# A change to a kernel

A Trainium2 kernel in Tile for eight cores. Each change is traced through the code before it is run; then its result is given, and at the end why.

## The inputs

From the reference program:

~~~python
D_MODEL = 1024
BATCH = 1
SEQ = 256
DEPTH = 2
GRID_W = 64
CTX_LEN = 256
EPS = 1e-6
N_MOD = 9
POOL_WIDTH = 256
POOL_WINDOWS = (2, 4, 8, 16)
POOL_GROUP = POOL_WIDTH // len(POOL_WINDOWS)
HYENA_WIDTH = 256
HYENA_ORDER = 2
HYENA_EMB_DIM = 33
HYENA_FILTER_ORDER = 64
HYENA_DECAY_TARGET = 1e-2
HYENA_FAST_DECAY_PCT = 0.3
HYENA_SLOW_DECAY_PCT = 1.5
HEAD_DIM = 64
N_Q_HEADS = 8
N_KV_HEADS = 2
GQA_GROUP = N_Q_HEADS // N_KV_HEADS
ATTN_WIDTH = N_Q_HEADS * HEAD_DIM
KV_WIDTH = N_KV_HEADS * HEAD_DIM
AXIS_DIM = HEAD_DIM // 2
ROPE_THETA = 10000.0
Q_BLOCK = 128
ATTN_SCALE = HEAD_DIM ** -0.5
HYENA_OFF = POOL_WIDTH
Q_OFF = HYENA_OFF + (HYENA_ORDER + 1) * HYENA_WIDTH
K_OFF = Q_OFF + ATTN_WIDTH
V_OFF = K_OFF + KV_WIDTH
IN_WIDTH = V_OFF + KV_WIDTH
MIX_WIDTH = POOL_WIDTH + HYENA_WIDTH + ATTN_WIDTH
D_FF = 2816
kernel_name = 'hymba_pool_hyena_gqa_prefix_dit_block'
~~~

The reference program's inputs, by name, type and shape, before any split over the cores:

~~~text
x: bfloat16 [1, 256, 1024]
c: bfloat16 [1, 1024]
ctx: bfloat16 [1, 256, 1024]
c_ctx: bfloat16 [1024]
norm_g: bfloat16 [2, 3, 1024]
w_mod: bfloat16 [2, 1024, 9216]
b_mod: bfloat16 [2, 9216]
ffn_w_gate: bfloat16 [2, 2, 1024, 2816]
ffn_w_up: bfloat16 [2, 2, 1024, 2816]
ffn_w_down: bfloat16 [2, 2, 2816, 1024]
w_in: bfloat16 [2, 1024, 1792]
w_out: bfloat16 [2, 1024, 1024]
pool_w: bfloat16 [2, 4, 64, 64]
pool_scale: bfloat16 [2, 256]
hyena_conv_w: bfloat16 [2, 3, 768]
hyena_conv_b: bfloat16 [2, 768]
hyena_f_w1: bfloat16 [2, 33, 64]
hyena_f_b1: bfloat16 [2, 64]
hyena_f_w2: bfloat16 [2, 64, 64]
hyena_f_b2: bfloat16 [2, 64]
hyena_f_w3: bfloat16 [2, 64, 1024]
hyena_sin_freq: bfloat16 [2, 2, 64]
hyena_bias: bfloat16 [2, 2, 256]
q_norm_g: bfloat16 [2, 64]
k_norm_g: bfloat16 [2, 64]
~~~

## The kernel

This version passes the check below.

~~~python
import math
import numpy as np
import concourse.bass as bass
from concourse import mybir
AX = ("core_a", "core_b", "hbm")
F16 = mybir.dt.float16
F32 = mybir.dt.float32
BF = mybir.dt.bfloat16
ACTF = mybir.ActivationFunctionType
ALU = mybir.AluOpType
AXL = mybir.AxisListType
GROUPS = [list(range(8))]
D, L, NL, DFF = 1024, 256, 2, 2816
FT = (128, 128, 96)
FF = 352
def input_shard_spec():
    return {
        "ffn_w_gate": (None, None, None, AX),
        "ffn_w_up": (None, None, None, AX),
        "ffn_w_down": (None, None, AX, None),
        "w_in": (None, AX, None),
    }
def _tables():
    t = np.arange(L, dtype=np.float64)
    f = np.arange(512)
    ang = lambda fr: 2 * np.pi * np.outer(t, fr) / 512.0
    re = lambda fr: np.cos(ang(np.asarray(fr)))
    im = lambda fr: -np.sin(ang(np.asarray(fr)))
    lo, hi = np.arange(128), np.arange(128, 256)
    im0z = im(lo)
    imn0 = im0z.copy()
    imn0[:, 0] = re([256])[:, 0]
    d0 = re(lo)
    d0[:, 0] = re([256])[:, 0]
    fwd = np.concatenate([re(lo), re(hi), imn0, im(hi), d0, im0z], axis=1)
    inv = np.concatenate([re(lo), re(hi), imn0, im(hi)], axis=1).T * (2.0 / 512)
    inv[0] *= 0.5
    inv[256] *= 0.5
    f32 = np.float32
    tl = np.linspace(0.0, 1.0, L).astype(f32)[:, None]
    bands = 16
    wa = (2.0 * math.pi * np.arange(L) / L).astype(f32)
    fr = np.linspace(1e-4, bands - 1, bands).astype(f32)
    a = wa[:, None] * fr[None]
    z = np.concatenate([tl, np.cos(a), -np.sin(a)], axis=-1)
    mx, mn = math.log(1e-2) / 0.3, math.log(1e-2) / 1.5
    deltas = np.linspace(mn, mx, 256).astype(f32)
    dec = np.exp(-tl * np.abs(deltas))
    dec2 = np.stack([dec, dec], axis=1).copy()
    dec2[0, 1] = 0.0
    pm = np.zeros((4, L, L))
    ti = np.arange(L)
    for gi, win in enumerate((2, 4, 8, 16)):
        l0 = np.clip(ti - win // 2, 0, L)
        h0 = np.clip(ti - win // 2 + win, 0, L)
        for q in range(L):
            pm[gi, l0[q]:h0[q], q] = 1.0 / (h0[q] - l0[q])
            pm[gi, q, q] -= 1.0
    rows = L // 64
    row = np.repeat(np.arange(rows), 64).astype(f32)
    col = np.tile(np.arange(64), rows).astype(f32)
    invf = 1.0 / (10000.0 ** (np.arange(0, 32, 2, dtype=f32) / 32))
    ar, ac = row[:, None] * invf, col[:, None] * invf
    an = np.concatenate([ar, ar, ac, ac], axis=-1)
    cos, sin = np.cos(an).T, np.sin(an).T
    cs = np.stack([np.concatenate([cos, cos]), np.concatenate([sin, sin])], axis=1)
    rt = np.zeros((128, 128))
    for b in (0, 64):
        for i in range(16):
            rt[b + 16 + i, b + i] = -1
            rt[b + i, b + 16 + i] = 1
            rt[b + 48 + i, b + 32 + i] = -1
            rt[b + 32 + i, b + 48 + i] = 1
    blk = np.zeros((128, 128))
    blk[:64, :64] = 1
    blk[64:, 64:] = 1
    p0 = np.zeros((8, 32), np.float32)
    p0[1] = p0[4] = 1
    h = np.float16
    return dict(
        fwd=fwd.reshape(2, 128, 768).transpose(1, 0, 2).astype(h),
        inv=inv.reshape(4, 128, 256).transpose(1, 0, 2).astype(h),
        zT=z.T.astype(h),
        dec=dec2.reshape(2, 128, 2, 256).transpose(1, 0, 2, 3).astype(h),
        pm=pm.reshape(4, 2, 128, 256).transpose(0, 2, 1, 3).astype(h),
        cs=cs.astype(np.float32),
        misc=np.concatenate([np.eye(128), blk, rt], axis=1).astype(h),
        p0=p0,
    )
def kernel(tc, ins, outs):
    nc = tc.nc
    out = outs[0]
    T = {k: nc.inline_tensor(np.ascontiguousarray(v), name="tb_" + k) for k, v in _tables().items()}
    V, S, G, PE, SY = nc.vector, nc.scalar, nc.gpsimd, nc.tensor, nc.sync
    from contextlib import ExitStack
    es = ExitStack()
    with es:
        cp = es.enter_context(tc.sbuf_pool(name="const", bufs=1))
        wp = es.enter_context(tc.sbuf_pool(name="wts", bufs=1))
        ex = es.enter_context(tc.sbuf_pool(name="exch", bufs=1))
        wk = es.enter_context(tc.sbuf_pool(name="work", bufs=2))
        pgu = es.enter_context(tc.psum_pool(name="pgu", bufs=2))
        pdn = es.enter_context(tc.psum_pool(name="pdn", bufs=4))
        pms = es.enter_context(tc.psum_pool(name="pms", bufs=2))
        def warm(t, n):
            for _ in range(n):
                PE.matmul(t, onesh[:], fill[:], start=True, stop=True)
        def misc(shape, dt=F32, busy=0):
            t = pms.tile([128, 512], F32, name="ms")
            warm(t[:], busy)
            n = int(np.prod(shape[1:]))
            v = t[:shape[0], :]
            if dt != F32:
                v = v.bitcast(dt)
            v = v[:, :n]
            if len(shape) == 3:
                v = v.rearrange("p (a b) -> p a b", a=shape[1])
            if len(shape) == 4:
                v = v.rearrange("p (a b c) -> p a b c", a=shape[1], b=shape[2])
            return v
        def after(i, j, sync):
            kind = mybir.DependencyClass.Sync if sync else mybir.DependencyClass.NoSync
            tc.add_manual_dep(i.ins, j.ins.name, mybir.DependencyInfo(kind, mybir.DependencyReason.DATA), reason="order")
        flight = []
        depth = [3, 1]
        def bulk(o_, i_):
            if depth[1] == 2:
                n = o_.shape[0] // 2
                depth[1] = 1
                bulk(o_[:n], i_[:n])
                bulk(o_[n:], i_[n:])
                depth[1] = 2
                return
            d = SY.dma_start(out=o_, in_=i_)
            if len(flight) >= depth[0]:
                after(d, flight[-depth[0]], True)
            flight.append(d)
        crow = cp.tile([16, 128], BF, name="crow")
        SY.dma_start(out=crow[0:8, :], in_=ins["c"][0, :].rearrange("(k p) -> k p", p=128))
        SY.dma_start(out=crow[8:16, :], in_=ins["c_ctx"][:].rearrange("(k p) -> k p", p=128))
        mc = cp.tile([128, 384], F16, name="mc")
        S.dma_start(out=mc[:], in_=T["misc"][:])
        ident, blk1, rotT = mc[:, 0:128], mc[:, 128:256], mc[:, 256:384]
        xin = wp.tile([128, 4, D], BF, name="xin")
        S.dma_start(out=xin[:, 0:2, :], in_=ins["ctx"][0].rearrange("(a p) d -> p a d", p=128))
        grow = cp.tile([48, 128], BF, name="grow")
        S.dma_start(out=grow[:], in_=ins["norm_g"][:].rearrange("l i (k p) -> (l i k) p", p=128))
        brow = [cp.tile([72, 128], BF, name=f"brow{l}") for l in range(NL)]
        for l in range(NL):
            S.dma_start(out=brow[l][:], in_=ins["b_mod"][l].rearrange("(k p) -> k p", p=128))
        zT = cp.tile([33, 256], F16, name="zT")
        G.dma_start(out=zT[:], in_=T["zT"][:])
        w1 = cp.tile([33, 2, 64], BF, name="fw1")
        G.dma_start(out=w1[:], in_=ins["hyena_f_w1"][:].rearrange("l k c -> k l c"))
        frow = cp.tile([4, 128], BF, name="frow")
        G.dma_start(out=frow[0:1, :], in_=ins["hyena_f_b1"][:].rearrange("(a l) c -> a (l c)", a=1))
        G.dma_start(out=frow[1:2, :], in_=ins["hyena_f_b2"][:].rearrange("(a l) c -> a (l c)", a=1))
        G.dma_start(out=frow[2:4, :].rearrange("i (l c) -> i l c", l=2), in_=ins["hyena_sin_freq"][:].rearrange("l i c -> i l c"))
        w2 = cp.tile([128, 128], BF, name="fw2")
        V.memset(w2[:], 0.0)
        for l in range(NL):
            G.dma_start(out=w2[64 * l:64 * l + 64, 64 * l:64 * l + 64], in_=ins["hyena_f_w2"][l])
        pid = SY.partition_id()
        c32 = SY.snap(pid * 32)
        c64 = SY.snap(pid * 64)
        cgrp = SY.snap(pid // 2)
        wmod = {}
        def bulk1(o_, i_):
            n, depth[1] = depth[1], 1
            bulk(o_, i_)
            depth[1] = n
        def load_wmod(l, g):
            w = wp.tile([128, 8, 384], BF, name="wmod", bufs=2)
            off = SY.snap(pid * 384 + g * 3072)
            n = 2 * depth[1]
            kk = 8 // n
            for q in range(n):
                bulk1(w[:, kk * q:kk * q + kk], ins["w_mod"][l, 128 * kk * q:128 * kk * (q + 1), bass.ds(off, 384)].rearrange("(k p) c -> p k c", p=128))
            wmod[l, g] = w
        wts = {}
        def load_gu(l, i):
            wg = wp.tile([128, 8, FF], BF, name="wg", bufs=2)
            wu = wp.tile([128, 8, FF], BF, name="wu", bufs=2)
            nq = 2 * depth[1]
            kk = 8 // nq
            for w, n in ((wg, "ffn_w_gate"), (wu, "ffn_w_up")):
                for q in range(nq):
                    bulk1(w[:, kk * q:kk * q + kk], ins[n][l, i, 128 * kk * q:128 * kk * (q + 1)].rearrange("(k p) f -> p k f", p=128))
            wts[l, i] = [wg, wu]
        def load_dn(l, i):
            wd = wp.tile([128, 3, D], BF, name="wd", bufs=2)
            bulk1(wd[:, 0, :], ins["ffn_w_down"][l, i, 0:128, :])
            bulk1(wd[:, 1, :], ins["ffn_w_down"][l, i, 128:256, :])
            bulk1(wd[:96, 2, :], ins["ffn_w_down"][l, i, 256:352, :])
            wts[l, i].append(wd)
        wir = {}
        def load_win(l):
            wir[l] = wp.tile([128, 1792], BF, name="wir", bufs=1)
            for q in range(2):
                bulk1(wir[l][:, 896 * q:896 * q + 896], ins["w_in"][l][:, 896 * q:896 * q + 896])
        load_wmod(0, 0)
        load_gu(0, 0)
        bulk(xin[:, 2:4, :], ins["x"][0].rearrange("(a p) d -> p a d", p=128))
        load_dn(0, 0)
        load_win(0)
        load_wmod(0, 1)
        xown = cp.tile([64, D], BF, name="xown")
        SY.dma_start(out=xown[0:32, :], in_=ins["x"][0, bass.ds(c32, 32), :])
        SY.dma_start(out=xown[32:64, :], in_=ins["ctx"][0, bass.ds(c32, 32), :])
        w3 = cp.tile([128, 4, 32], BF, name="fw3")
        for l in range(NL):
            SY.dma_start(out=w3[64 * l:64 * l + 64], in_=ins["hyena_f_w3"][l].rearrange("k (o c) -> k o c", o=4)[:, :, bass.ds(c32, 32)])
        hb = cp.tile([1, 2, 2, 32], BF, name="hb")
        SY.dma_start(out=hb[:], in_=ins["hyena_bias"][:].rearrange("(a l) o c -> a l o c", a=1)[:, :, :, bass.ds(c32, 32)])
        dec = cp.tile([128, 2, 2, 32], F16, name="dec")
        SY.dma_start(out=dec[:], in_=T["dec"][:, :, :, bass.ds(c32, 32)])
        fwd = cp.tile([128, 2, 768], F16, name="fwd")
        bulk(fwd[:], T["fwd"][:])
        prow = cp.tile([12, 128], BF, name="prow")
        cwv = ins["hyena_conv_w"][:].rearrange("l t (j c) -> (l t) j c", j=3)
        SY.dma_start(out=prow[0:6, 32:128].rearrange("t (j c) -> t j c", j=3), in_=cwv[:, :, bass.ds(c32, 32)])
        cbv = ins["hyena_conv_b"][:].rearrange("l (j c) -> l j c", j=3)
        SY.dma_start(out=prow[6:8, 32:128].rearrange("t (j c) -> t j c", j=3), in_=cbv[:, :, bass.ds(c32, 32)])
        G.dma_start(out=prow[0:8, 0:32], in_=T["p0"][:])
        G.dma_start(out=prow[8:10, 0:64], in_=ins["q_norm_g"][:])
        G.dma_start(out=prow[8:10, 64:128], in_=ins["k_norm_g"][:])
        for hf in range(2):
            G.dma_start(out=prow[10:12, hf * 64:hf * 64 + 64], in_=ins["k_norm_g"][:])
        cs = cp.tile([128, 2, 256], F32, name="cs")
        bulk(cs[:], T["cs"][:])
        inv = cp.tile([128, 4, 256], F16, name="inv")
        bulk(inv[:], T["inv"][:])
        pmt = cp.tile([128, 2, 256], F16, name="pmt")
        SY.dma_start(out=pmt[:], in_=T["pm"][bass.ds(cgrp, 1)].rearrange("o p a t -> p (o a) t"))
        wo = wp.tile([128, 2, D], BF, name="wo")
        SY.dma_start(out=wo[32:64], in_=ins["w_out"][:, bass.ds(SY.snap(c32 + 256), 32), :].rearrange("l p d -> p l d"))
        SY.dma_start(out=wo[64:128], in_=ins["w_out"][:, bass.ds(SY.snap(c64 + 512), 64), :].rearrange("l p d -> p l d"))
        c64g = SY.snap(cgrp * 64)
        og = wp.tile([64, 2, D], BF, name="og")
        SY.dma_start(out=og[:], in_=ins["w_out"][:, bass.ds(c64g, 64), :].rearrange("l p d -> p l d"))
        pw = cp.tile([32, 2, 64], BF, name="pw")
        SY.dma_start(out=pw[:], in_=ins["pool_w"][:].rearrange("l g c d -> (g c) l d")[bass.ds(c32, 32)])
        psr = cp.tile([1, 2, 64], BF, name="psr")
        SY.dma_start(out=psr[:], in_=ins["pool_scale"][:].rearrange("(a l) c -> a l c", a=1)[:, :, bass.ds(c64g, 64)])
        depth[:] = [2, 2]
        load_wmod(0, 2)
        load_gu(0, 1)
        load_dn(0, 1)
        load_win(1)
        load_wmod(1, 0)
        load_gu(1, 0)
        load_dn(1, 0)
        load_wmod(1, 1)
        load_wmod(1, 2)
        load_gu(1, 1)
        load_dn(1, 1)
        identb = cp.tile([128, 128], BF, name="identb")
        V.tensor_copy(identb[:], ident)
        onesh = cp.tile([128, 128], F16, name="onesh")
        V.memset(onesh[:], 1.0)
        fill = cp.tile([128, 512], F16, name="fill")
        V.memset(fill[:], 1.0)
        epst = cp.tile([128, 1], F32, name="epst")
        V.memset(epst[:], 1e-6)
        a2a = {s: [ex.tile([128, 8, 256], F16, name=f"a2a{s}{i}") for i in range(1)] for s in "xc"}
        yb = {s: [ex.tile([128, 8, 256], F16, name=f"y{s}{i}") for i in range(2)] for s in "xc"}
        mdr = {(l, g): ex.tile([128, 24, 2], F32, name=f"mdr{l}{g}") for l in range(NL) for g in range(3)}
        wil = [ex.tile([128, 8, 320], BF, name=f"wil{l}") for l in range(NL)]
        fin = ex.tile([128, 8, 256], BF, name="fin")
        shared = [t[:] for s in "xc" for t in a2a[s] + yb[s]] + [t[:] for t in mdr.values()] + [t[:] for t in wil] + [fin[:]]
        NX = 6 + 2 + 10 + 9 + 2 + 5 + 8
        cc = es.enter_context(tc.collective(replica_groups=GROUPS, shared_outs=shared, sems=NX))
        semi = iter(cc.sems)
        def allgather(dst, src):
            sem = next(semi)
            inc = cc.remote_dma_broadcast_einops(dst, src, remote_sem=sem, repeat="R p f -> S p R f")
            cc.wait_inc(sem, 16, acquire=[dst])
        def alltoall(dst, src):
            sem = next(semi)
            cc.remote_dma_broadcast_einops(dst, src, remote_sem=sem, rearrange="R p S f -> S p R f")
            cc.wait_inc(sem, 16, acquire=[dst])
        one = cp.tile([128, 1], F32, name="one")
        V.memset(one[:], 1.0)
        def sigmoid(dst, src, n):
            r = [S.activation(dst, src, ACTF.Exp, scale=-1.0),
                 S.activation(dst, dst, ACTF.Ln, bias=one[:n]),
                 S.activation(dst, dst, ACTF.Exp, scale=-1.0)]
            return r
        pre0 = S.preload_act_table_set("natural_log_exp_and_others")
        csig = cp.tile([16, 128], F32, name="csig")
        tab6 = sigmoid(csig[:], crow[:], 16)
        after(tab6[0], pre0, False)
        csil = cp.tile([16, 128], F16, name="csil")
        V.tensor_tensor(csil[:], csig[:], crow[:], op=ALU.mult)
        def squares0(s):
            rsl = []
            for hf in (1, 0):
                ti = hf + (2 if s == "x" else 0)
                sq = wk.tile([128, 4, 256], F16, name="pT", bufs=1)[:].rearrange("p a b -> p (a b)") if hf else wk.tile([128, D], F16, name="sq0", bufs=1)[:]
                ss = cp.tile([128, 1], F32, name=f"ss0{s}{hf}")
                if hf == 0:
                    S.activation(sq, xin[:, ti, :], ACTF.Square, scale=1.0 / 32, accum_out=ss[:])
                else:
                    V.scalar_tensor_tensor(sq, xin[:, ti, :], 1.0 / 1024, xin[:, ti, :], op0=ALU.mult, op1=ALU.mult, accum_out=ss[:])
                rsl.append(ss)
            return rsl
        ss0 = {"c": squares0("c")}
        cps = misc([128, 16], F16)
        PE.transpose(cps, csil[:], ident[:16, :16])
        cT = cp.tile([128, 2, 8], F16, name="cT")
        V.tensor_copy(cT[:].rearrange("p s k -> p (s k)"), cps)
        mod = {}
        def mod_send(l, g):
            w = wmod[l, g]
            ps = misc([128, 3, 2])
            for i in range(3):
                for k in range(8):
                    PE.matmul(ps[:, i, :], w[:, k, i * 128:(i + 1) * 128], cT[:, :, k], start=(k == 0), stop=(k == 7))
            sb = wk.tile([128, 6], F32, name="modsb")
            V.tensor_copy(sb[:], ps.rearrange("p a b -> p (a b)"))
            r = mdr[l, g]
            allgather(r[:].rearrange("p (R i) s -> p R (i s)", R=8), sb[:])
        def mod_recv(l, g):
            r = mdr[l, g]
            m = cp.tile([128, 3, 8, 2], F32, name=f"mod{l}{g}")
            V.tensor_tensor(m[:].rearrange("p j m s -> p (j m) s"), r[:],
                            bT[l][:, g * 24:(g + 1) * 24].unsqueeze(2).broadcast_to([128, 24, 2]), op=ALU.add)
            a = cp.tile([128, 8, 2], F32, name=f"moda{l}{g}")
            V.scalar_tensor_tensor(a[:], m[:, 1], 1.0, gT[:, l * 3 + g, :].unsqueeze(2).broadcast_to([128, 8, 2]), op0=ALU.add, op1=ALU.mult)
            gt = cp.tile([128, 8, 2], F32, name=f"modg{l}{g}")
            G.tensor_scalar_mul(gt[:], m[:, 2], 1.0 if g == 1 else 0.5)
            mod[l, g] = (a[:], m[:, 0], gt[:])
        SI = {"x": 0, "c": 1}
        KA, KB = {}, {}
        hdn = {}
        def filter_net(i, part):
            if part == 0:
                if i == 0:
                    fps = misc([128, 4], BF)
                    PE.transpose(fps, frow[:], identb[:4, :4])
                    fT = cp.tile([128, 4], F32, name="fT")
                    V.tensor_copy(fT[:], fps)
                    hdn["T"] = fT
                fT = hdn["T"]
                ps = misc([128, 256])
                if i == 0:
                    PE.matmul(ps, w1[:].rearrange("k l c -> k (l c)"), zT[:], start=True, stop=True)
                else:
                    PE.matmul(ps, w2[:], hdn[0][:], start=True, stop=True)
                a = wk.tile([128, 256], F32, name="fa")
                V.tensor_scalar(a[:], ps, fT[:, i:i + 1], fT[:, 2 + i:3 + i], op0=ALU.add, op1=ALU.mult)
                kq = wk.tile([128, 256], F32, name="fk", bufs=1)
                V.tensor_scalar(kq[:], a[:], 1.0 / (2 * math.pi), 12582912.0, op0=ALU.mult, op1=ALU.add)
                V.tensor_scalar_add(kq[:], kq[:], -12582912.0)
                V.scalar_tensor_tensor(a[:], kq[:], -2 * math.pi, a[:], op0=ALU.mult, op1=ALU.add)
                V.tensor_scalar(a[:], a[:], 3.1415925, -3.1415925, op0=ALU.min, op1=ALU.max)
                hdn["a", i] = a
            if part == 1:
                if i == 0:
                    S.preload_act_table_set("silu_and_others")
                hn_ = cp.tile([128, 256], F16, name=f"fh{i}")
                S.activation(hn_[:], hdn["a", i][:], ACTF.Sin)
                hdn[i] = hn_
                if i == 1:
                    S.preload_act_table_set("natural_log_exp_and_others")
        pre6s = []
        t6 = S.activation
        def act6(o_, i_, f_, **kw):
            i = t6(o_, i_, f_, **kw)
            if pre6s:
                after(i, pre6s[-1], False)
            tab6.append(i)
            return i
        def prep_filter(l):
            hd = hdn[1][64 * l:64 * l + 64]
            kf = wk.tile([128, 2, 4, 32], F32, name="kf", bufs=1)
            ab = wk.tile([128, 2, 128], F16, name="kab", bufs=1)
            for tt in range(2):
                ps = misc([128, 2, 2, 32])
                PE.matmul(ps.rearrange("p a b c -> p (a b c)"), hd[:, tt * 128:(tt + 1) * 128],
                          w3[64 * l:64 * l + 64].rearrange("p a b -> p (a b)"), start=True, stop=True)
                for o in range(2):
                    V.tensor_tensor(kf[:, tt, 2 * o:2 * o + 2, :], ps[:, o], dec[:, tt], op=ALU.mult)
                S.activation(ab[:, tt, :], kf[:, tt].rearrange("p a b -> p (a b)"), ACTF.Abs)
            yield
            l1p = misc([128, 2, 2, 32])
            for tt in range(2):
                PE.matmul(l1p.rearrange("p a b c -> p (a b c)"), onesh[:], ab[:, tt, :], start=(tt == 0), stop=(tt == 1))
            l1s = wk.tile([128, 2, 32], F32, name="l1s", bufs=1)
            V.tensor_copy(l1s[:], l1p[:, :, 0, :])
            l1 = wk.tile([128, 2, 32], F32, name="l1", bufs=1)
            V.tensor_tensor(l1[:], l1p[:, :, 1, :], l1s[:], op=ALU.add)
            rl = wk.tile([128, 64], F32, name="rl", bufs=1)
            V.reciprocal(rl[:], l1[:].rearrange("p a b -> p (a b)"))
            Pt = wk.tile([128, 2, 2, 32], F16, name="Pt", bufs=1)
            Mt = wk.tile([128, 2, 2, 32], F16, name="Mt", bufs=1)
            kv = kf[:].rearrange("p t (o d) c -> p t o d c", d=2)
            for tt in range(2):
                V.tensor_tensor(Mt[:, tt], kv[:, tt, :, 0, :], kv[:, tt, :, 1, :], op=ALU.subtract)
            hl = wk.tile([1, 2, 32], F32, name="hl", bufs=1)
            V.tensor_tensor(hl[:], hb[:, l], l1[0:1], op=ALU.mult)
            V.tensor_tensor(kv[0:1, 0, :, 0, :], kv[0:1, 0, :, 0, :], hl[:], op=ALU.add)
            for tt in range(2):
                V.tensor_tensor(Pt[:, tt], kv[:, tt, :, 0, :], kv[:, tt, :, 1, :], op=ALU.add)
            yield
            ps = misc([128, 5, 64])
            for j, (src, col) in enumerate(((Pt, 0), (Pt, 1), (Pt, 4), (Mt, 5), (Mt, 3))):
                for tt in range(2):
                    PE.matmul(ps[:, j, :], fwd[:, tt, col * 128:(col + 1) * 128],
                              src[:, tt].rearrange("p a b -> p (a b)"), start=(tt == 0), stop=(tt == 1))
            ka = cp.tile([128, 2, 4, 32], F32, name=f"KA{l}")
            kb = cp.tile([128, 2, 4, 32], F32, name=f"KB{l}")
            rlv = rl[:].rearrange("p (o c) -> p o c", o=2)
            for i, j in enumerate((0, 1, 2, 1)):
                V.tensor_tensor(ka[:, :, i, :], ps[:, j, :].rearrange("p (o c) -> p o c", o=2), rlv, op=ALU.mult)
            for i, j in enumerate((3, 4)):
                V.tensor_tensor(kb[:, :, i, :], ps[:, j, :].rearrange("p (o c) -> p o c", o=2), rlv, op=ALU.mult)
            V.tensor_scalar_mul(kb[:, :, 2:4, :], kb[:, :, 0:2, :], -1.0)
            KA[l], KB[l] = ka, kb
            yield
        h = {}
        def own():
            for s, o in (("x", 0), ("c", 32)):
                ps = misc([128, 8, 32], BF)
                for m in range(8):
                    PE.transpose(ps[:, m, :], xown[o:o + 32, m * 128:(m + 1) * 128], identb[o:o + 32, o:o + 32])
                t = wk.tile([128, 8, 32], F32, name=f"h{s}")
                V.tensor_copy(t[:], ps)
                h[s] = t
        nT = {s: wp.tile([128, 8, 256], F16, name=f"nT{s}") for s in "cx"}
        def norm0(s, busy=0):
            for hf, ss in zip((1, 0), ss0[s]):
                rs = wk.tile([128, 1], F32, name="rs0")
                act6(rs[:], ss[:], ACTF.Ln, bias=epst[:])
                act6(rs[:], rs[:], ACTF.Exp, scale=-0.5)
                ti = hf + (2 if s == "x" else 0)
                n = wk.tile([128, D], F16, name="n0")
                V.tensor_scalar_mul(n[:], xin[:, ti, :], rs[:])
                pt = pdn.tile([128, 8, 128], F16, name="dn")
                warm(pt[:].rearrange("p a b -> p (a b)").bitcast(F32), busy)
                for m in range(8):
                    PE.transpose(pt[:, m, :], n[:, m * 128:(m + 1) * 128], ident)
                if True:
                    V.tensor_copy(nT[s][:, :, hf * 128:(hf + 1) * 128], pt[:])
                yield
        gcos, gsin, prm, dw = {}, {}, {}, {}
        def prep_params():
            ps = misc([128, 12], BF)
            PE.transpose(ps, prow[:], identb[:12, :12])
            pall = cp.tile([128, 12], F32, name="prm")
            V.tensor_copy(pall[:], ps)
            V.tensor_scalar_mul(pall[0:64, 8:10], pall[0:64, 8:10], 0.125)
            for l in range(NL):
                prm[l] = dict(w0=pall[:, 3 * l:3 * l + 1], w1=pall[:, 3 * l + 1:3 * l + 2], w2=pall[:, 3 * l + 2:3 * l + 3],
                              b=pall[:, 6 + l:7 + l], qk=pall[:, 8 + l:9 + l], kg=pall[:, 10 + l:11 + l])
                gc = cp.tile([128, 256], F16, name=f"gcos{l}")
                G.tensor_scalar_mul(gc[:], cs[:, 0, :], prm[l]["qk"])
                gs = cp.tile([128, 256], F16, name=f"gsin{l}")
                G.tensor_scalar_mul(gs[:], cs[:, 1, :], prm[l]["qk"])
                gcos[l], gsin[l] = gc, gs
                d = cp.tile([128, 4, 128], BF, name=f"dw{l}")
                for j, n in enumerate(("w0", "w1", "w2", "b")):
                    G.tensor_scalar_mul(d[:, j, :], identb[:], prm[l][n])
                dw[l] = d
        def prep_wout(l):
            pt = misc([64, 32], BF)
            PE.transpose(pt, pw[:, l, :], identb[:32, :32])
            sc = misc([64, 1], BF)
            PE.transpose(sc, psr[:, l, :], identb[:1, :1])
            scs = wk.tile([64, 1], F32, name="scs")
            V.tensor_copy(scs[:], sc)
            pws = wk.tile([64, 32], F16, name="pws", bufs=1)
            V.tensor_scalar_mul(pws[:], pt, scs[:])
            yield
            for hf in range(2):
                w = misc([32, 512])
                PE.matmul(w, pws[:], og[:, l, hf * 512:(hf + 1) * 512], start=True, stop=True)
                S.copy(wo[0:32, l, hf * 512:(hf + 1) * 512], w)
                yield
        def prep_win(l):
            w = wir[l]
            sd = wp.tile([128, 8, 320], BF, name="wis", bufs=1)
            for j in range(4):
                G.tensor_copy(sd[:, :, j * 32:(j + 1) * 32], w[:, j * 256:(j + 1) * 256].rearrange("p (s c) -> p s c", s=8))
            G.tensor_copy(sd[:, :, 128:192], w[:, 1024:1536].rearrange("p (s c) -> p s c", s=8))
            for kv in range(2):
                for hd in range(2):
                    c0 = 1536 + kv * 128 + hd * 64
                    G.tensor_copy(sd[:, 4 * hd:4 * hd + 4, 192 + 64 * kv:256 + 64 * kv],
                                  w[:, c0:c0 + 64].unsqueeze(1).broadcast_to([128, 4, 64]))
            alltoall(wil[l][:], sd[:])
        cnt = {"x": 0, "c": 0}
        ycnt = {"x": 0, "c": 0}
        def ffn(l, i, s, y, busy=0):
            wg, wu, wd = wts[l, i]
            nparts = 2 if (l, s) == (1, "x") else 1
            act = wk.tile([128, 3, 256], F16, name=f"act{s}", bufs=1)
            for ft, fs in enumerate(FT):
                ps = pgu.tile([128, 2, 256], F32, name="gu")
                if ft == 0:
                    warm(ps[:].rearrange("p a b -> p (a b)"), busy)
                for j, w in enumerate((wg, wu)):
                    for k in range(8):
                        PE.matmul(ps[:fs, j, :], w[:, k, ft * 128:ft * 128 + fs], y(k), start=(k == 0), stop=(k == 7))
                    yield
                e = wk.tile([128, 256], F32, name="sig")
                act6(e[:fs], ps[:fs, 0, :], ACTF.Exp, scale=-1.0)
                act6(e[:fs], e[:fs], ACTF.Ln, bias=one[:fs])
                act6(e[:fs], e[:fs], ACTF.Exp, scale=-1.0)
                gu = wk.tile([128, 256], F32, name="gup")
                V.tensor_copy(gu[:fs], ps[:fs, 0, :])
                V.tensor_tensor(gu[:fs], gu[:fs], ps[:fs, 1, :], op=ALU.mult)
                V.tensor_tensor(act[:fs, ft, :], e[:fs], gu[:fs], op=ALU.mult)
                yield
            dn = [pdn.tile([128, 2, 256], F32, name="dn") for _ in range(4)]
            for part in ((0, 1), (2,)):
                for m in range(8):
                    for ft in part:
                        fs = FT[ft]
                        PE.matmul(dn[m // 2][:, m % 2, :], wd[:fs, ft, m * 128:(m + 1) * 128], act[:fs, ft, :],
                                  start=(ft == 0 and m % 2 == 0), stop=(ft == 2 and m % 2 == 1))
                    if m == 3 and part == (0, 1):
                        yield
                if part == (2,):
                    send(s, dn, (l, 2 * i), nparts)
                yield
        def send(s, dn, lg, parts=1):
            snd = wk.tile([128, 8, 8, 32], F16, name=f"snd{s}", bufs=1)
            dst = a2a[s][0]
            gt = mod[lg][2]
            for q in range(4):
                o_ = snd[:, :, 2 * q:2 * q + 2, :].rearrange("p s m i -> p m s i")
                i_ = dn[q][:].rearrange("p m (s i) -> p m s i", s=8)
                if q % 2:
                    for m in range(2):
                        S.activation(o_[:, m], i_[:, m], ACTF.Identity, scale=gt[:, 2 * q + m, SI[s]:SI[s] + 1])
                else:
                    V.tensor_tensor(o_, i_, gt[:, 2 * q:2 * q + 2, SI[s]].unsqueeze(2).unsqueeze(3).broadcast_to([128, 2, 8, 32]), op=ALU.mult)
                if parts == 2 and q % 2:
                    m = 4 * (q // 2)
                    alltoall(dst[:, :, 32 * m:32 * m + 128], snd[:, :, m:m + 4, :].rearrange("p s m i -> p s (m i)"))
            if parts == 1:
                alltoall(dst[:], snd[:].rearrange("p s m i -> p s (m i)"))
            pend[s] = (dst, parts)
        pend = {}
        pre = {}
        def resid(s, l, g, g2, busy=0):
            si = SI[s]
            r, parts = pend[s]
            n = 8 // parts
            t = pdn.tile([128, 512], F32, name="dn")
            warm(t[:], busy)
            last = g2 is None
            hn = wk.tile([128, 8, 32], BF if last else F32, name="ob" if last else f"h{s}")
            if not last:
                a = mod[g2][0]
                sq = wk.tile([128, 8, 32], F16, name=f"sq{s}", bufs=1)
                ha = wk.tile([128, 8, 32], F16, name=f"ha{s}", bufs=1)
            for q in range(parts):
                ms = slice(n * q, n * q + n)
                for R in range(8):
                    PE.matmul(t[:, 32 * n * q:32 * n * (q + 1)], ident, r[:, R, 32 * n * q:32 * n * (q + 1)], start=(R == 0), stop=(R == 7))
            for q in range(parts):
                ms = slice(n * q, n * q + n)
                ps = t[:, 32 * n * q:32 * n * (q + 1)].rearrange("p (a b) -> p a b", a=n)
                V.tensor_tensor(hn[:, ms], h[s][:, ms], ps, op=ALU.add)
                if not last:
                    S.activation(sq[:, ms], hn[:, ms], ACTF.Square, scale=1.0 / 32)
            if not last:
                V.tensor_tensor(ha[:], hn[:], a[:, :, si].unsqueeze(2).broadcast_to([128, 8, 32]), op=ALU.mult)
                pre[s] = (sq, ha)
            h[s] = hn
        def norm(s, l, g, busy=0, parts=1):
            si = SI[s]
            _, b, _ = mod[l, g]
            sq, ha = pre[s]
            ss = misc([128, 32], busy=busy)
            for m in range(8):
                PE.matmul(ss, onesh[:], sq[:, m, :], start=(m == 0), stop=(m == 7))
            rl = wk.tile([128, 32], F32, name=f"rl{s}", bufs=1)
            rs = wk.tile([128, 32], F16, name=f"rs{s}", bufs=1)
            act6(rl[:], ss, ACTF.Ln, bias=epst[:])
            act6(rs[:], rl[:], ACTF.Exp, scale=-0.5)
            yo = wk.tile([128, 8, 32], F16, name=f"yo{s}", bufs=1)
            dst = yb[s][ycnt[s] % 2]
            ycnt[s] += 1
            n = 8 // parts
            for q in range(parts):
                ms = slice(n * q, n * q + n)
                V.tensor_tensor(ha[:, ms], ha[:, ms], rs[:].unsqueeze(1).broadcast_to([128, n, 32]), op=ALU.mult)
                V.tensor_tensor(yo[:, ms], ha[:, ms], b[:, ms, si].unsqueeze(2).broadcast_to([128, n, 32]), op=ALU.add)
                allgather(dst[:, :, 32 * n * q:32 * n * (q + 1)], yo[:, ms].rearrange("p m i -> p (m i)"))
            return dst[:].rearrange("p r (m i) -> p r m i", m=8)
        qT = {s: cp.tile([128, 256], F16, name=f"qT{s}") for s in "xc"}
        kT = cp.tile([128, 512], F16, name="kT")
        vp = {s: cp.tile([128, 2, 128], F16, name=f"vp{s}") for s in "xc"}
        upad = {s: cp.tile([128, 2, 128], F16, name=f"up{s}") for s in "xc"}
        tp = {s: [cp.tile([128, 4, 128], F16, name=f"tp{s}{i}") for i in range(2)] for s in "xc"}
        gx = {s: cp.tile([128, 256], F16, name=f"gx{s}") for s in "xc"}
        p16 = {s: cp.tile([128, 258], F16, name=f"p16{s}") for s in "xc"}
        for s in "xc":
            G.memset(p16[s][:], 0.0)
            G.memset(qT[s][:], 0.0)
            G.memset(vp[s][:], 0.0)
            G.memset(upad[s][:], 0.0)
            for t in tp[s]:
                G.memset(t[:], 0.0)
            G.memset(gx[s][:], 1.0)
        G.memset(kT[:], 0.0)
        def proj(l, ps, c0, yv):
            for k in range(8):
                PE.matmul(ps, wil[l][:, k, c0:c0 + 128], yv[:, :, k, :], start=(k == 0), stop=(k == 7))
            return ps
        def qk_norm(sq, pool=None):
            ss = misc([128, 256])
            PE.matmul(ss, blk1, sq[:], start=True, stop=True)
            r = wk.tile([128, 256], F32, name="qr")
            act6(r[:], ss, ACTF.Ln, bias=epst[:])
            act6(r[:], r[:], ACTF.Exp, scale=-0.5)
            return r
        def values(s, vs):
            pv = misc([128, 2, 128], F16)
            for tt in range(2):
                PE.transpose(pv[:, tt, :], vs[:, tt * 128:(tt + 1) * 128], ident)
            S.copy(vp[s][:, :, 64:128], pv[:, :, 64:128])
        def keys(l, s, yv):
            kv = proj(l, misc([128, 256]), 192, yv)
            vs = wk.tile([128, 256], F16, name="vs", bufs=1)
            sq = wk.tile([128, 256], F16, name="qsq", bufs=1)
            S.activation(sq[:], kv, ACTF.Square, scale=0.125)
            t = wk.tile([128, 256], F32, name="qt1", bufs=1)
            V.tensor_scalar_mul(t[:], kv, prm[l]["kg"])
            S.copy(vs[:], kv)
            yield
            r = qk_norm(sq)
            V.tensor_tensor(kT[0:64, 256:512], t[0:64], r[0:64], op=ALU.mult)
            values(s, vs)
            yield
        def mixer(l, s, yv, busy=0):
            p = prm[l]
            nparts = 2 if (l, s) == (1, "x") else 1
            nj = 0 if (l, s) == (0, "x") else 2
            o = 0 if s == "x" else 256
            gA = pgu.tile([128, 2, 256], F32, name="gu")
            warm(gA[:].rearrange("p a b -> p (a b)"), busy)
            pA = proj(l, gA[:, 0, :], 0, yv)
            pp = p16[s]
            S.copy(pp[:, 1:257], pA)
            yield
            pB = proj(l, pdn.tile([128, 2, 256], F32, name="dn")[:, 0, :], 128, yv)
            sq = wk.tile([128, 256], F16, name="qsq", bufs=1)
            S.activation(sq[:], pB, ACTF.Square, scale=0.125)
            yield
            tps = pdn.tile([128, 512], F32, name="dn")[:, 0:192].rearrange("p (a b) -> p a b", a=2)
            for tt in range(2):
                for j in range(3):
                    PE.matmul(tps[:, tt, :], pp[:, j + tt * 128:j + tt * 128 + 128], dw[l][:, j, 0:96], start=(j == 0), stop=False)
                PE.matmul(tps[:, tt, :], onesh[:], dw[l][:, 3, 0:96], start=False, stop=True)
            vx = wk.tile([128, 2, 64], F16, name="vx")
            V.tensor_copy(vx[:], tps[:, :, 32:96])
            S.copy(upad[s][:, :, 0:32], tps[:, :, 0:32])
            if s == "x":
                qc = wk.tile([128, 256], F16, name="qc", bufs=1)
                V.tensor_tensor(qc[:], pB, gcos[l][:], op=ALU.mult)
                qs = wk.tile([128, 256], F16, name="qs", bufs=1)
                V.tensor_tensor(qs[:], pB, gsin[l][:], op=ALU.mult)
            else:
                tq_ = wk.tile([128, 256], F32, name="qt1", bufs=1)
                V.tensor_scalar_mul(tq_[:], pB, p["qk"])
            yield
            r = qk_norm(sq)
            def dft(cur, t1, t2, o_):
                U = misc([128, 4, 32], busy=nj)
                for i in range(4):
                    for tt in range(2):
                        PE.matmul(U[:, i, :], fwd[:, tt, i * 128:(i + 1) * 128], cur[:, tt, :], start=(tt == 0), stop=(tt == 1))
                V.tensor_tensor(t1, U, KA[l][:, o_], op=ALU.mult)
                V.tensor_tensor(t2, U, KB[l][:, o_], op=ALU.mult)
            ko, nk = (0, 4) if s == "x" else (256, 2)
            pT = wk.tile([128, 4, 256], F16, name="pT", bufs=1)
            prs = []
            def scores(qt):
                sc = pdn.tile([128, 512], F32, name="dn")[:, :nk * 128]
                PE.matmul(sc, qT[s][:, qt * 128:(qt + 1) * 128], kT[:, ko:ko + nk * 128], start=True, stop=True)
                mx = wk.tile([128, 1], F32, name="mx")
                V.tensor_reduce(mx[:], sc, axis=AXL.X, op=ALU.max, negate=True)
                pr = wk.tile([128, 512], F16, name="pr")
                sm = wk.tile([128, 1], F32, name="sm")
                act6(pr[:, :nk * 128], sc, ACTF.Exp, bias=mx[:], accum_out=sm[:])
                prs.append((pr, sm))
            def flip(qt):
                pr, sm = prs[qt]
                dg = wk.tile([128, 128], F16, name="dg")
                V.reciprocal(sm[:], sm[:])
                V.tensor_scalar_mul(dg[:], ident, sm[:])
                tp_ = pdn.tile([128, 4, 128], F32, name="dn")
                warm(tp_[:].rearrange("p a b -> p (a b)"), nj if qt == 0 else 0)
                for kt in range(nk):
                    PE.matmul(tp_[:, kt, :], pr[:, kt * 128:(kt + 1) * 128], dg[:], start=True, stop=True)
                (S.copy if qt == 0 else V.tensor_copy)(pT[:, :nk, qt * 128:(qt + 1) * 128], tp_[:, :nk, :])
            vs = wk.tile([128, 256], F16, name="vs", bufs=1)
            t1 = wk.tile([128, 4, 32], F16, name="t1")[:]
            t2 = wk.tile([128, 4, 32], F16, name="t2")[:]
            dft(vx[:, :, 0:32], t1, t2, 0)
            if s == "x":
                tq_ = pdn.tile([128, 512], F32, name="dn")[:, 0:256]
                PE.matmul(tq_, ident, qc[:], start=True, stop=False)
                PE.matmul(tq_, rotT, qs[:], start=False, stop=True)
            yield
            kv = proj(l, pdn.tile([128, 512], F32, name="dn")[:, 0:256], 192, yv)
            S.copy(vs[:], kv)
            V.tensor_tensor(kT[0:64, o:o + 256], tq_[64:128], r[64:128], op=ALU.mult)
            V.tensor_tensor(qT[s][0:64, :], tq_[0:64], r[0:64], op=ALU.mult)
            yc = misc([128, 2, 32])
            for tt in range(2):
                for i in range(4):
                    for tq, n in ((t1, i), (t2, (i + 2) % 4)):
                        PE.matmul(yc[:, tt, :], inv[:, i, tt * 128:(tt + 1) * 128], tq[:, n, :],
                                  start=(i == 0 and tq is t1), stop=(i == 3 and tq is t2))
            y1 = wk.tile([128, 2, 32], F16, name="y1")
            V.tensor_tensor(y1[:], yc, vx[:, :, 32:64], op=ALU.mult)
            yield
            scores(0)
            values(s, vs)
            yield
            scores(1)
            for j in range(3):
                PE.matmul(gA[:, 1, :], dw[l][:, j, :], pp[:, j:j + 256], start=(j == 0), stop=(j == 2))
            S.activation(gx[s][32:64, :], gA[96:128, 1, :], ACTF.Identity, bias=p["b"][96:128])
            dft(y1[:], tp[s][0][:, :, 32:64], tp[s][1][:, :, 32:64], 1)
            yield
            mix = pgu.tile([128, 2, 256], F32, name="gu")[:, 0, :]
            for tt in range(2):
                PE.matmul(mix, upad[s][:, tt, :], pmt[:, tt, :], start=(tt == 0), stop=False)
            flip(0)
            flip(1)
            for i in range(4):
                for tq, n in ((tp[s][0], i), (tp[s][1], (i + 2) % 4)):
                    PE.matmul(mix, tq[:, n, :], inv[:, i, :], start=False, stop=False)
            yield
            for kt in range(nk):
                src = vp["x"][:, kt, :] if (s == "x" and kt < 2) else vp["c"][:, kt % 2, :]
                PE.matmul(mix, src, pT[:, kt, :], start=False, stop=(kt == nk - 1))
            dn = [pdn.tile([128, 2, 256], F32, name="dn") for _ in range(4)]
            warm(dn[0][:].rearrange("p a b -> p (a b)"), nj)
            mx_ = wk.tile([128, 256], F16, name="mixs", bufs=1)
            V.tensor_tensor(mx_[:], mix, gx[s][:], op=ALU.mult)
            yield
            for m in range(8):
                PE.matmul(dn[m // 2][:, m % 2, :], wo[:, l, m * 128:(m + 1) * 128], mx_[:], start=True, stop=True)
            send(s, dn, (l, 1), nparts)
            yield
        y0l = {}
        def y0(s):
            a, b, _ = mod[0, 0]
            t = nT[s]
            for k in range(8):
                a_, b_ = a[:, k, SI[s]:SI[s] + 1], b[:, k, SI[s]:SI[s] + 1]
                if k in (2, 5, 7):
                    S.activation(t[:, k, :], t[:, k, :], ACTF.Identity, scale=a_, bias=b_)
                else:
                    V.tensor_scalar(t[:, k, :], t[:, k, :], a_, b_, op0=ALU.mult, op1=ALU.add)
            y0l[s] = lambda k: t[:, k, :]
        def gy(v):
            return lambda k: v[:, :, k, :]
        def stream(s):
            yield from ffn(0, 0, s, y0l[s], 4 if s == "c" else 0)
            for l in range(NL):
                resid(s, l, 0, (l, 1), 3 if (l, s) == (1, "x") else 0)
                yield
                v = norm(s, l, 1, parts=2 if (l, s) == (1, "x") else 1)
                yield
                if l == 1 and s == "c":
                    yield from keys(l, s, v)
                    return
                yield from mixer(l, s, v, 9 if l else 0)
                resid(s, l, 1, (l, 2), 9 if l else 0)
                yield
                v = norm(s, l, 2, 5 if l else 0, parts=1 + l)
                yield
                yield from ffn(l, 1, s, gy(v), 11 if l else 0)
                resid(s, l, 2, (1, 0) if l == 0 else None, 9 if l else 0)
                yield
                if l == 0:
                    v = norm(s, 1, 0)
                    yield
                    yield from ffn(1, 0, s, gy(v))
        st = {s: stream(s) for s in "cx"}
        es.enter_context(tc.manual_schedule(engines={mybir.EngineType.PE, mybir.EngineType.DVE, mybir.EngineType.Activation, mybir.EngineType.Pool}))
        def run(prog):
            for tok in prog.split():
                s, n = tok[0], int(tok[1:])
                for _ in range(n):
                    next(gens[s], None)
        gens = {"n": norm0("c"), "m": norm0("x"), "f": prep_filter(0), "F": prep_filter(1), "w": prep_wout(0), "W": prep_wout(1)}
        gens.update(st)
        run("n1")
        mod_send(0, 0)
        run("n1")
        gps = misc([128, 48], BF)
        PE.transpose(gps, grow[:], identb[:48, :48])
        gT = cp.tile([128, 6, 8], F32, name="gT")
        V.tensor_copy(gT[:].rearrange("p i k -> p (i k)"), gps)
        bT = []
        for l in range(NL):
            bps = misc([128, 72], BF)
            PE.transpose(bps, brow[l][:], identb[:72, :72])
            b = cp.tile([128, 72], F32, name=f"bT{l}")
            V.tensor_copy(b[:], bps)
            bT.append(b)
        mod_recv(0, 0)
        y0("c")
        ss0["x"] = squares0("x")
        run("c8 m1 c1 m1")
        y0("x")
        prep_win(0)
        filter_net(0, 0)
        run("c2")
        filter_net(0, 1)
        mod_send(0, 1)
        run("c1")
        own()
        filter_net(1, 0)
        filter_net(1, 1)
        run("x2")
        prep_params()
        run("x1")
        mod_recv(0, 1)
        run("x1 f1 x1 w1 x1 c1 x2 f1 c1 x1 w1 x1 x1 w1")
        mod_send(0, 2)
        run("x1 f1")
        run("c2 x1 c2 x1 c1")
        mod_recv(0, 2)
        run("c2 x2 c1 x1 c1 x1 c1")
        run("x3 c2 x1 c1 x1 c1 x1")
        run("c5 x1 c1 x1 c1 F1 c2")
        mod_send(1, 0)
        run("c1")
        prep_win(1)
        run("x4")
        mod_recv(1, 0)
        run("c1 x3 c1 x2 F1 x2")
        mod_send(1, 1)
        run("x1")
        run("c4")
        mod_recv(1, 1)
        run("x1 c3 x1 c2 F1 c3")
        run("x1 W1 x3 c1 x3 c1 x2 W1 x2 W1")
        mod_send(1, 2)
        run("x1")
        run("c1 x2 c1")
        mod_recv(1, 2)
        run("x10 x2 x12 x1")
        ob = h["x"]
        os_ = wk.tile([128, 256], BF, name="os", bufs=1)
        ov = out[0].rearrange("(r i) (q f) -> q i r f", r=8, q=4)
        for hf in range(2):
            op = pdn.tile([128, 2, 128], BF, name="dn")
            p0 = 64 * hf
            for m in range(4 * hf, 4 * hf + 4):
                q = 32 * (m // 2)
                PE.transpose(op[q:q + 32, m % 2, :], ob[:, m, :], identb[:], tile_position=(0, q))
            V.tensor_copy(os_[p0:p0 + 64, :], op[p0:p0 + 64].rearrange("p a b -> p (a b)"))
            allgather(fin[p0:p0 + 64], os_[p0:p0 + 64, :])
            for q in (2 * hf, 2 * hf + 1):
                (SY if q % 2 else S).dma_start(out=ov[q], in_=fin[32 * q:32 * q + 32])
~~~

## The check

Each version is built for the chip and then run in the instruction-level simulator with its race detector on. The run must end, and the outputs must be finite and agree with the reference within bounds. A version can fail by a data race, a semaphore race, a deadlock, NaN or inf, wrong values, a read of memory that it has not written, or a refusal by the build. The simulator fills memory that was never written with NaN and refuses most reads of bytes that still belong to an earlier tile. Tile gives a tile its slot at its first write; tiles of one tag take their slots in the order in which the code first writes them, while other ready work may be reordered; a deadlock over slots is found when the kernel is built.

## Change 1, to the kernel above

~~~diff
--- before.py
+++ after.py
@@ -138,6 +138,7 @@
         crow = cp.tile([16, 128], BF, name="crow")
         SY.dma_start(out=crow[0:8, :], in_=ins["c"][0, :].rearrange("(k p) -> k p", p=128))
         SY.dma_start(out=crow[8:16, :], in_=ins["c_ctx"][:].rearrange("(k p) -> k p", p=128))
+        pre0 = S.preload_act_table_set("natural_log_exp_and_others")
         mc = cp.tile([128, 384], F16, name="mc")
         S.dma_start(out=mc[:], in_=T["misc"][:])
         ident, blk1, rotT = mc[:, 0:128], mc[:, 128:256], mc[:, 256:384]
@@ -286,7 +287,6 @@
                  S.activation(dst, dst, ACTF.Ln, bias=one[:n]),
                  S.activation(dst, dst, ACTF.Exp, scale=-1.0)]
             return r
-        pre0 = S.preload_act_table_set("natural_log_exp_and_others")
         csig = cp.tile([16, 128], F32, name="csig")
         tab6 = sigmoid(csig[:], crow[:], 16)
         after(tab6[0], pre0, False)
@@ -299,7 +299,9 @@
                 sq = wk.tile([128, 4, 256], F16, name="pT", bufs=1)[:].rearrange("p a b -> p (a b)") if hf else wk.tile([128, D], F16, name="sq0", bufs=1)[:]
                 ss = cp.tile([128, 1], F32, name=f"ss0{s}{hf}")
                 if hf == 0:
-                    S.activation(sq, xin[:, ti, :], ACTF.Square, scale=1.0 / 32, accum_out=ss[:])
+                    i = S.activation(sq, xin[:, ti, :], ACTF.Square, scale=1.0 / 32, accum_out=ss[:])
+                    if s == "c":
+                        after(i, tab6[2], False)
                 else:
                     V.scalar_tensor_tensor(sq, xin[:, ti, :], 1.0 / 1024, xin[:, ti, :], op0=ALU.mult, op1=ALU.mult, accum_out=ss[:])
                 rsl.append(ss)
@@ -341,28 +343,26 @@
                     fT = cp.tile([128, 4], F32, name="fT")
                     V.tensor_copy(fT[:], fps)
                     hdn["T"] = fT
-                fT = hdn["T"]
                 ps = misc([128, 256])
                 if i == 0:
                     PE.matmul(ps, w1[:].rearrange("k l c -> k (l c)"), zT[:], start=True, stop=True)
                 else:
                     PE.matmul(ps, w2[:], hdn[0][:], start=True, stop=True)
+                hdn["p", i] = ps
+            if part == 1:
+                fT = hdn["T"]
                 a = wk.tile([128, 256], F32, name="fa")
-                V.tensor_scalar(a[:], ps, fT[:, i:i + 1], fT[:, 2 + i:3 + i], op0=ALU.add, op1=ALU.mult)
+                V.tensor_scalar(a[:], hdn["p", i], fT[:, i:i + 1], fT[:, 2 + i:3 + i], op0=ALU.add, op1=ALU.mult)
                 kq = wk.tile([128, 256], F32, name="fk", bufs=1)
                 V.tensor_scalar(kq[:], a[:], 1.0 / (2 * math.pi), 12582912.0, op0=ALU.mult, op1=ALU.add)
                 V.tensor_scalar_add(kq[:], kq[:], -12582912.0)
                 V.scalar_tensor_tensor(a[:], kq[:], -2 * math.pi, a[:], op0=ALU.mult, op1=ALU.add)
                 V.tensor_scalar(a[:], a[:], 3.1415925, -3.1415925, op0=ALU.min, op1=ALU.max)
                 hdn["a", i] = a
-            if part == 1:
-                if i == 0:
-                    S.preload_act_table_set("silu_and_others")
+            if part == 2:
                 hn_ = cp.tile([128, 256], F16, name=f"fh{i}")
                 S.activation(hn_[:], hdn["a", i][:], ACTF.Sin)
                 hdn[i] = hn_
-                if i == 1:
-                    S.preload_act_table_set("natural_log_exp_and_others")
         pre6s = []
         t6 = S.activation
         def act6(o_, i_, f_, **kw):
@@ -429,20 +429,31 @@
                 h[s] = t
         nT = {s: wp.tile([128, 8, 256], F16, name=f"nT{s}") for s in "cx"}
         def norm0(s, busy=0):
-            for hf, ss in zip((1, 0), ss0[s]):
+            pts = []
+            def scale(hf, ss):
                 rs = wk.tile([128, 1], F32, name="rs0")
                 act6(rs[:], ss[:], ACTF.Ln, bias=epst[:])
                 act6(rs[:], rs[:], ACTF.Exp, scale=-0.5)
-                ti = hf + (2 if s == "x" else 0)
                 n = wk.tile([128, D], F16, name="n0")
-                V.tensor_scalar_mul(n[:], xin[:, ti, :], rs[:])
-                pt = pdn.tile([128, 8, 128], F16, name="dn")
-                warm(pt[:].rearrange("p a b -> p (a b)").bitcast(F32), busy)
+                V.tensor_scalar_mul(n[:], xin[:, hf + (2 if s == "x" else 0), :], rs[:])
+                return n
+            def flip0(n, late=False):
+                pt = misc([128, 8, 128], F16) if late else pdn.tile([128, 8, 128], F16, name="dn")[:]
                 for m in range(8):
                     PE.transpose(pt[:, m, :], n[:, m * 128:(m + 1) * 128], ident)
-                if True:
-                    V.tensor_copy(nT[s][:, :, hf * 128:(hf + 1) * 128], pt[:])
-                yield
+                return pt
+            n1 = scale(1, ss0[s][0])
+            yield
+            p1 = flip0(n1)
+            yield
+            n0 = scale(0, ss0[s][1])
+            yield
+            V.tensor_copy(nT[s][:, :, 128:256], p1)
+            yield
+            p0 = flip0(n0, s == "x")
+            yield
+            V.tensor_copy(nT[s][:, :, 0:128], p0)
+            yield
         gcos, gsin, prm, dw = {}, {}, {}, {}
         def prep_params():
             ps = misc([128, 12], BF)
@@ -504,6 +515,11 @@
                         PE.matmul(ps[:fs, j, :], w[:, k, ft * 128:ft * 128 + fs], y(k), start=(k == 0), stop=(k == 7))
                     yield
                 e = wk.tile([128, 256], F32, name="sig")
+                if (l, i, s) == (0, 0, "c") and ft < 2:
+                    S.activation(e[:fs], ps[:fs, 0, :], ACTF.Silu)
+                    V.tensor_tensor(act[:fs, ft, :], e[:fs], ps[:fs, 1, :], op=ALU.mult)
+                    yield
+                    continue
                 act6(e[:fs], ps[:fs, 0, :], ACTF.Exp, scale=-1.0)
                 act6(e[:fs], e[:fs], ACTF.Ln, bias=one[:fs])
                 act6(e[:fs], e[:fs], ACTF.Exp, scale=-1.0)
@@ -794,8 +810,14 @@
                     next(gens[s], None)
         gens = {"n": norm0("c"), "m": norm0("x"), "f": prep_filter(0), "F": prep_filter(1), "w": prep_wout(0), "W": prep_wout(1)}
         gens.update(st)
+        run("n3")
+        S.preload_act_table_set("silu_and_others")
         run("n1")
         mod_send(0, 0)
+        filter_net(0, 0)
+        filter_net(0, 1)
+        run("n1")
+        filter_net(0, 2)
         run("n1")
         gps = misc([128, 48], BF)
         PE.transpose(gps, grow[:], identb[:48, :48])
@@ -808,25 +830,26 @@
             b = cp.tile([128, 72], F32, name=f"bT{l}")
             V.tensor_copy(b[:], bps)
             bT.append(b)
+        filter_net(1, 0)
         mod_recv(0, 0)
         y0("c")
+        filter_net(1, 1)
+        filter_net(1, 2)
         ss0["x"] = squares0("x")
-        run("c8 m1 c1 m1")
+        run("c8")
+        S.preload_act_table_set("natural_log_exp_and_others")
+        run("m4 c3 m2")
         y0("x")
-        prep_win(0)
-        filter_net(0, 0)
-        run("c2")
-        filter_net(0, 1)
-        mod_send(0, 1)
         run("c1")
         own()
-        filter_net(1, 0)
-        filter_net(1, 1)
+        prep_win(0)
         run("x2")
+        mod_send(0, 1)
+        run("x1")
         prep_params()
-        run("x1")
+        run("x2")
         mod_recv(0, 1)
-        run("x1 f1 x1 w1 x1 c1 x2 f1 c1 x1 w1 x1 x1 w1")
+        run("x1 w1 c1 x2 f1 c1 x1 w1 x1 w1 x1 f1")
         mod_send(0, 2)
         run("x1 f1")
         run("c2 x1 c2 x1 c1")
~~~

### Trace

1. Hunks in order, no judgement.
   - `pre0` moves up to before the `mc` DMA.
   - In `squares0`, the "c" Square on ScalarE gains a NoSync edge from `tab6[2]`.
   - `filter_net` splits from two parts into three. Its PSUM tile (tag "ms") is kept as `hdn["p", i]`, and both inner table preloads go.
   - `norm0` now has six yields. `flip0` uses a "dn" tile, or an "ms" tile when `late`.
   - `ffn(0,0,"c")` uses Silu for ft 0 and 1.
   - The opening program is reordered: preloads, `filter_net`, `own`, `prep_win(0)`, `mod_send(0,1)`, `prep_params`, and the x, c, f and w tokens.

2. `pre0`: `S` exists at the new place and the call takes no tile. `after(tab6[0], pre0, False)` still finds the name. The new edge orders the Square behind the last sigmoid instruction. Could it close a cycle? `tab6` needs `crow` and `one`; the Square needs `xin`. Neither chain reads the other, so there is no cycle.

3. Generator counts. `norm0("c")` gets n3, n1, n1, n1 = 6: scale(1), flip, scale(0), copy of 128:256, flip, copy of 0:128. The sixth copy is emitted before `y0("c")`, so both halves of `nT["c"]` are written. `norm0("x")` gets m4 and m2 = 6, ahead of `y0("x")`. Its first `next` reads `ss0["x"]`, which is assigned earlier, before `run("c8")`.

4. Stream counts. `ffn` gives 3×3 yields plus 3 in the down part = 12. The c tokens are 8+3+1 = 12, where the old ones were 8+1+2+1 = 12. For x, the new tokens are 2+1+2, then 1+2+1+1+1, then 1 after `mod_send(0,2)`: 5+6+1 = 12. The old ones were 2+1, then 1+1+1+2+1+1+1, then 1 = 12. The f tokens are 3 in both versions, and so are the w tokens. All later programs therefore meet the same generator positions.

5. "dn" slots (4). The first writes are c p1, c p0, x p1, then c's four down tiles. Call them slots 0, 1, 2, then 3, 0, 1, 2. Does the last down tile wait on something later? x p1 is copied in `m4`, before `c3`; c p1 and p0 are copied in the n steps. All of those reads come earlier on VectorE. After `c3` the four "dn" tiles are held until `send`, in `c1`. Between them stands `m2`, whose `flip0(n0, s == "x")` would need a fifth "dn" tile. With `late` true it takes "ms" instead, so the slot cycle does not arise. Similarly, x holds four "dn" tiles from x10 to x12; between those points come w1, f1, `mod_send(0,2)`, which use only "ms".

6. "ms" slots (2). `mod_send(0,0)` takes A; `fps` takes B; the filter tile C takes A's slot after the `modsb` copy. `filter_net(0, 1)` reads C at once. Then the `grow` and two `brow` tiles come and go, each copied straight away. `filter_net(1, 0)` takes G, read by `filter_net(1, 1)`. Between stand `mod_recv(0, 0)` and `y0("c")`, which take no "ms" tile. Could a third tile be written while two are held? After G the next one is x's late flip, copied in the same `m2`. No cycle.

7. Late flip operands: `misc([128, 8, 128], F16)` bitcasts 512 fp32 to 1024 fp16, exactly 8×128, one 2 KiB bank. Each transpose writes an aligned run of 128 fp16, an even count, so the Trainium skill's pairing rule for 2-byte transposes puts every element at its own address.

8. `filter_net` names. `fT` is now read in part 1 from `hdn["T"]`, set in the i=0 part 0. `hdn[0]` is written by part 2 before `filter_net(1, 0)` uses it as matmul input. `hdn[1]` is written before the first f token. Tag "fa" has two buffers for two tiles; "fk" has one, its reader preceding the next writer on VectorE. "n0" has two: x's first waits for c's p1 transposes, emitted earlier.

9. Table sets. Does Ln or Exp meet the silu set? After the silu preload the ScalarE work is Sin, Identity in `y0("c")`, Sin, the x Square, and two Silu. In `c8` the ft 2 step stops after both matmul groups. The natural-log preload follows, then `m4` with Ln and Exp, then ft 2's Exp. The manual schedule keeps that program order. The Trainium skill says the back end also places a load before an activation needing one.

10. Silu branch: `act = silu(gate) * up` equals the old sigmoid·gate·up. `e` is fp32 in SBUF and the VectorE op has a single PSUM input, `ps[:fs, 1, :]`. Could ScalarE and VectorE meet in the one bank? VectorE reads `e`, which Silu writes, so it starts after. The branch yields before `continue`, so the count stays three. `i` in the test is the function's parameter and is not rebound.

11. Program moves. `own()` precedes c's thirteenth step, the residual that reads `h["c"]`. `mod_recv(0, 1)` precedes that step too, giving `mod[0, 1]`. x takes five steps before it, all inside `ffn(0,0)`, which need only `y0l["x"]`. `prep_params` still precedes both mixers.

12. Exchanges. c's `send` now comes before `prep_win(0)` and `mod_send(0, 1)`. Each call takes its own semaphore from `cc.sems`; none is added and every core runs the same order. Weight loads: `load_wmod(0,2)` waits for `mod_send(0, 0)`, `load_win(1)` for `prep_win(0)`, `load_wmod(1,0)` for `mod_send(0, 1)`. Do any of these three need a load queued behind them? They use `wmod(0,0)`, `wir(0)` and `wmod(0,1)`, all queued ahead. No cycle. Reuse of `a2a["c"]` is unchanged, since c's own sequence is unchanged.

13. Weighing. No certain fault was met. The riskiest new access is x's second transpose while four "dn" tiles are held, closed by `misc([128, 8, 128], F16) if late`. The filter tile held across `y0("c")` is next, closed by the absence of any "ms" write between. A small residue remains in the Silu table's accuracy and the altered exchange order. The forecast is a pass.

Verdict before the run: it passes the check (chance of passing: 87 in 100).

### Result

The version passed the check.

## Why change 1 passed

A near version deadlocked:

~~~text
concourse.bass_interp.DeadlockException: Deadlock detected!
Tile dn_570 (needed by I-571, InstMatmult from kernel.py::443) is waiting for a slot of tag 'dn' (without tag= or offset=, a tile's tag is its name) of pool 'pdn' (bufs=4); all of that tag's slots are held by dn_550, dn_551, dn_552, dn_553.
Tile wir_217 (needed by I-218, InstDMACopy from kernel.py::134) is waiting for a slot of tag 'wir' (without tag= or offset=, a tile's tag is its name) of pool 'wts' (bufs=1); all of that tag's slots are held by wir_157.
If the tiles on a line above must be live at the same time, raise bufs= for their tag or give some of them another tag.
[cut]
~~~

From that version to this one:

~~~diff
--- before.py
+++ after.py
@@ -438,6 +438,6 @@
                 V.tensor_scalar_mul(n[:], xin[:, hf + (2 if s == "x" else 0), :], rs[:])
                 return n
-            def flip0(n):
-                pt = pdn.tile([128, 8, 128], F16, name="dn")
+            def flip0(n, late=False):
+                pt = misc([128, 8, 128], F16) if late else pdn.tile([128, 8, 128], F16, name="dn")[:]
                 for m in range(8):
                     PE.transpose(pt[:, m, :], n[:, m * 128:(m + 1) * 128], ident)
@@ -449,9 +449,9 @@
             n0 = scale(0, ss0[s][1])
             yield
-            V.tensor_copy(nT[s][:, :, 128:256], p1[:])
-            yield
-            p0 = flip0(n0)
-            yield
-            V.tensor_copy(nT[s][:, :, 0:128], p0[:])
+            V.tensor_copy(nT[s][:, :, 128:256], p1)
+            yield
+            p0 = flip0(n0, s == "x")
+            yield
+            V.tensor_copy(nT[s][:, :, 0:128], p0)
             yield
         gcos, gsin, prm, dw = {}, {}, {}, {}
~~~

The weakest place is `run("m4 c3 m2")`. After `c8`, `c3` takes the context stream to its eleventh step. The tenth and eleventh write all four "dn" tiles of `ffn(0, 0, "c")`; `pdn` has `bufs=4`. They are released only by `send`, in the twelfth step, the `run("c1")` after `y0("x")`. Between stands `m2`, whose flip needs a fifth bank.

The line that keeps it right is `pt = misc([128, 8, 128], F16) if late else ...`, called as `flip0(n0, s == "x")`. It takes an "ms" tile, and no other "ms" tile is first written between that flip and its copy.

In the near version `flip0(n)` always took "dn". The message fits: dn_570 waits on PE while dn_550 to dn_553 hold every slot. PE is on the manual schedule, so the closing down-projection matmuls stand behind the blocked transpose, and `send` cannot release anything. The `wir` line is likely a consequence: `prep_win(0)`, which reads `wir_157`, comes later in the program, behind that `send` on Pool.

The rule comes from the check and the message: a tag's first writes go in code order and each needs a free slot. In the passing kernel before the change, `run("c8 m1 c1 m1")` finished both x flips before any down tile was written.

The trace in hindsight. The forecast was right. Step 5 decided it: it placed the four held "dn" tiles against `m2` and named the late branch, which is exactly what the near version lacks. Step 6 completed it by showing that "ms" has room.

Step 11's "x takes five steps before it" is right for `mod_recv(0, 1)`, which follows `x2`, `x1` and `x2`. Before c's thirteenth step x takes a sixth, the leading `x1` of the long run. The conclusion holds for both, since the sixth is still inside `ffn(0, 0)`.

The other counts recompute: 12 for c, 12 for x, 3 each for f and w. The pass settles, for the simulator, step 13's doubts about the Silu table and the exchange order; on a chip both are not run.

To carry over. When a manual schedule moves a transpose between another stream's accumulating matmuls and the step that evacuates them, count the live tiles of that PSUM tag at that point against its `bufs`.
